# A change to a kernel

A Trainium2 kernel in raw Bass for eight cores. Each change is traced through the code before it is run; then its result is given, and at the end why.

## The inputs

From the reference program:

~~~python
D_MODEL = 1024
BATCH = 8
SEQ = 2048
DEPTH = 2
MIX_WIDTH = D_MODEL // 2
RET_HEADS = 4
RET_V_DIM = MIX_WIDTH // RET_HEADS
RET_QK_DIM = RET_V_DIM // 2
RET_CHUNK = 128
SC_WIDTH = MIX_WIDTH
SC_KERNEL = 3
CF_WIDTH = MIX_WIDTH
CF_KERNEL = 31
N_BRANCH = 3
D_FF = int(round(8 * D_MODEL / 3 / 256)) * 256
FFN_KERNEL = 3
ROPE_BASE = 10000.0
EPS = 1e-6
IN_SIZES = [RET_HEADS * RET_QK_DIM, RET_HEADS * RET_QK_DIM, MIX_WIDTH, MIX_WIDTH,
            SC_WIDTH, SC_WIDTH, SC_WIDTH, CF_WIDTH, CF_WIDTH, N_BRANCH * D_MODEL]
IN_WIDTH = sum(IN_SIZES)
def setup_inputs(seed: int = 0) -> dict:
    key = jax.random.key(seed)
    ks = jax.random.split(key, 20)
    f32 = jnp.float32
    def w(k, shape, fan_in):
        return jax.random.normal(k, shape, f32) * (fan_in ** -0.5)
    def gain(k, shape):
        return 1.0 + 0.02 * jax.random.normal(k, shape, f32)
    def small(k, shape):
        return 0.01 * jax.random.normal(k, shape, f32)
    L = DEPTH
    return {
        "x": jax.random.normal(ks[0], (BATCH, SEQ, D_MODEL), f32),
        "norm_mix_pre": gain(ks[1], (L, D_MODEL)),
        "norm_mix_post": gain(ks[2], (L, D_MODEL)),
        "norm_ffn_pre": gain(ks[3], (L, D_MODEL)),
        "norm_ffn_post": gain(ks[4], (L, D_MODEL)),
        "w_in": w(ks[5], (L, D_MODEL, IN_WIDTH), D_MODEL),
        "w_ret_out": w(ks[6], (L, MIX_WIDTH, D_MODEL), MIX_WIDTH),
        "sc_conv_w": w(ks[7], (L, SC_KERNEL, SC_WIDTH), SC_KERNEL),
        "w_sc_out": w(ks[8], (L, SC_WIDTH, D_MODEL), SC_WIDTH),
        "cf_conv_w": w(ks[9], (L, CF_KERNEL, CF_WIDTH), CF_KERNEL),
        "cf_conv_b": small(ks[10], (L, CF_WIDTH)),
        "cf_ln_g": gain(ks[11], (L, CF_WIDTH)),
        "cf_ln_b": small(ks[12], (L, CF_WIDTH)),
        "w_cf_out": w(ks[13], (L, CF_WIDTH, D_MODEL), CF_WIDTH),
        "w_o": w(ks[14], (L, D_MODEL, D_MODEL), D_MODEL),
        "w_up": w(ks[15], (L, D_MODEL, 2 * D_FF), D_MODEL),
        "ffn_conv_w": w(ks[16], (L, FFN_KERNEL, 2 * D_FF), FFN_KERNEL),
        "w_down": w(ks[17], (L, D_FF, D_MODEL), D_FF),
    }
~~~

## The kernel

This version passes the check below. Parts that the changes do not touch are left out, as marked.

~~~python
import numpy as np
import concourse.bass as bass
import concourse.mybir as mybir
from concourse.bass_utils import run_bass_kernel_spmd
F32 = mybir.dt.float32
BF16 = mybir.dt.bfloat16
AF = mybir.ActivationFunctionType
ALU = mybir.AluOpType
D = 1024
SEQ = 2048
NL = 2
NFF = 22
# ... lines 13 to 18 left out
C_ID, C_DM, C_XI, C_ZS, C_GC, C_DL = 0, 128, 640, 896, 1152, 1154
NCST = 1186
# ... lines 21 to 37 left out
def prep_layer_stream(inp, l):
# ... lines 39 to 44 left out
    for j in range(4):
        s = slice(j * 128, (j + 1) * 128)
# ... lines 47 to 51 left out
    for f in range(8):
        s = slice(f * 128, (f + 1) * 128)
# ... lines 54 to 60 left out
    for j in range(NFF):
        s = slice(j * 128, (j + 1) * 128)
# ... lines 63 to 90 left out
def make_consts():
    cst = np.zeros((128, NCST), np.float64)
    cst[:, C_ID:C_ID + 128] = np.eye(128)
    cst[:, C_DL:C_DL + 32] = np.tile(0.5 * np.eye(32), (4, 1))
# ... lines 95 to 97 left out
    for h in range(4):
        dm = np.where(c >= m, gam[h] ** np.maximum(c - m, 0), 0.0) * 0.125
        sl_ = [0, 2, 1, 3][h]
        cst[:, C_DM + sl_ * 128:C_DM + (sl_ + 1) * 128] = dm
        cst[:, C_ZS + h * 64:C_ZS + (h + 1) * 64] = (0.125 * gam[h] ** (127 - np.arange(128)))[:, None]
    p = np.arange(128)
    for ch in range(2):
        hh = ch * 2 + p // 64
        xi = gam[hh][:, None] ** (np.arange(128)[None, :] + 1.0)
        cst[:, C_XI + ch * 128:C_XI + (ch + 1) * 128] = xi
        cst[:, C_GC + ch] = gam[hh] ** 128
# ... lines 109 to 113 left out
    return cst.astype(np.float32), rope.astype(np.float32)
class Sem:
    def __init__(self, nc, name):
        self.name = name
        self.h = nc.alloc_semaphore(name=name)
        self.n = 0
        self.at = {}
    def inc(self, key, by=1):
        self.n += by
        self.at[key] = self.n
        return by
    def note(self, key):
        self.at[key] = self.n
    def count(self, key):
        return self.at.get(key, 0)
class Sketch:
    def wait_ge(self, *a):
        return self
    def then_inc(self, *a):
        return self
# ... lines 134 to 141 left out
    def wait_ge(self, sem, key):
        v = sem.count(key)
        if self.past.get(sem.name, 0) < v:
            self.past[sem.name] = v
            self.e.wait_ge(sem.h, v)
# ... lines 147 to 155 left out
    def take(self, key, sem, freed_key, n=1, at=None):
# ... lines 157 to 165 left out
def build():
# ... lines 167 to 172 left out
    cst_d = nc.dram_tensor("cst", [128, NCST], F32, kind="ExternalInput").ap()
# ... lines 174 to 178 left out
    CST = nc.alloc_sbuf_tensor("CST", [128, NCST], F32)
# ... lines 180 to 208 left out
    QT, KT, QXT = place(24, [2, 1024], BF16), place(28, [2, 1024], BF16), place(32, [2, 1024], BF16)
    ROPE = [place(66, [2, 512], F32), place(36, [2, 512], F32)]
    PR, PX = [place(40 + 4 * i, [2, 512], F32) for i in range(2)], [place(8 + 4 * i, [2, 512], F32) for i in range(2)]
# ... lines 212 to 237 left out
    top = 0
    for i, (s, name) in enumerate(stream):
        size = 2 * offs[name][1] * offs[name][2]
        if top + size > RING_B:
            top = 0
        lies.append((top, top + size))
        over.append(max([j for j in range(i) if lies[j][0] < top + size and lies[j][1] > top], default=-1))
        top += size
    def ring(s, name):
        lo, hi = lies[block_no[(s, name)]]
        return RING[:, lo // 2:hi // 2].rearrange("p (k n) -> p k n", n=offs[name][2])
    def before(s, i):
        return (s, i - 1) if i > 0 else (s - 2, 7)
    with nc.cleanup_on_exit():
        id_in, cst_in, pv_in, wd_in = Sem(nc, "id_in"), Sem(nc, "cst_in"), Sem(nc, "pv_in"), Sem(nc, "wd_in")
        gpost_in, gpre_in = Sem(nc, "gpost_in"), Sem(nc, "gpre_in")
        x_in = [Sem(nc, "x_in%d" % i) for i in range(8)]
        rope_in = [Sem(nc, "rope_in%d" % i) for i in range(2)]
        ring_in = [Sem(nc, "ring_in%d" % i) for i in range(8)]
        out_sent = [Sem(nc, "out_sent%d" % i) for i in range(8)]
        sh_in = [Sem(nc, "sh_in%d" % i) for i in range(4)]
        px_in = [Sem(nc, "px_in%d" % i) for i in range(2)]
        pre_mm, qk_mm, ret_mm, sc_mm = Sem(nc, "pre_mm"), Sem(nc, "qk_mm"), Sem(nc, "ret_mm"), Sem(nc, "sc_mm")
        cf_mm, ln_mm, mrg_mm, y_mm, up_mm = Sem(nc, "cf_mm"), Sem(nc, "ln_mm"), Sem(nc, "mrg_mm"), Sem(nc, "y_mm"), Sem(nc, "up_mm")
        pre_act, qk_act, ret_act, sc_act, cf_act = Sem(nc, "pre_act"), Sem(nc, "qk_act"), Sem(nc, "ret_act"), Sem(nc, "sc_act"), Sem(nc, "cf_act")
        ln_pool, ln_act, mrg_act, post_act, up_act = Sem(nc, "ln_pool"), Sem(nc, "ln_act"), Sem(nc, "mrg_act"), Sem(nc, "post_act"), Sem(nc, "up_act")
        cst_dve = Sem(nc, "cst_dve")
        pre_dve, qk_dve, ret_dve, sc_dve = Sem(nc, "pre_dve"), Sem(nc, "qk_dve"), Sem(nc, "ret_dve"), Sem(nc, "sc_dve")
        cf_dve, ln_dve, mrg_dve, post_dve = Sem(nc, "cf_dve"), Sem(nc, "ln_dve"), Sem(nc, "mrg_dve"), Sem(nc, "post_dve")
        up_dve = Sem(nc, "up_dve")
        qk_pool, pre_pool, post_pool, ret_pool, up_pool = Sem(nc, "qk_pool"), Sem(nc, "pre_pool"), Sem(nc, "post_pool"), Sem(nc, "ret_pool"), Sem(nc, "up_pool")
        sems = [id_in, cst_in, pv_in, wd_in, gpost_in, gpre_in, *x_in, *rope_in, *ring_in, *out_sent, *sh_in, *px_in,
                pre_mm, qk_mm, ret_mm, sc_mm, cf_mm, ln_mm, mrg_mm, y_mm, up_mm,
                pre_act, qk_act, ret_act, sc_act, cf_act, ln_act, mrg_act, post_act, up_act,
                cst_dve, pre_dve, qk_dve, ret_dve, sc_dve, cf_dve, ln_dve, mrg_dve, post_dve, up_dve,
                qk_pool, pre_pool, post_pool, ret_pool, up_pool, ln_pool]
        banks = Banks((cst_in, "none"))
        def bank(key):
            return PS[:, banks.at[key], :]
        def pair(key):
            b = banks.at[key]
            return PS[:, b:b + 2, :].rearrange("p a b -> p (a b)")
        def bank_b(key):
            return PS[:, banks.at[key], :].bitcast(BF16)[:, 0:512]
        def bank_w(key):
            return PS[:, banks.at[key], :].bitcast(BF16)
        HS = [0, 2, 1, 3]
        def tensor_prog(pe):
            def block_ready(s, name):
                i = block_no[(s, name)]
                pe.wait_ge(ring_in[i % 8], i)
            def ht_ready(s, sub, t):
                pe.wait_ge(pre_act, (s, sub, t, "ht"))
            def transposes(s, sub, t, spare=None):
                k = (s, sub, t)
                if spare is None:
                    b, free = banks.take(("tr",) + k, pre_act, k + ("ht",))
                    pe.wait_ge(*free)
                else:
                    banks.at[("tr",) + k] = spare
                pe.wait_ge(pre_dve, k + ("hn",))
                for kc in range(8):
                    tr = pe.e.transpose(out=bank_w(("tr",) + k)[:, kc * 128:(kc + 1) * 128], in_=HN[sub][t % 2][:, kc * 128:(kc + 1) * 128],
                                        identity=IDB[:])
                tr.then_inc(pre_mm.h, pre_mm.inc(k))
            def qk(s, which, pt):
                W = ring(s, which)
                block_ready(s, which)
                ht_ready(s, "m", pt * 4 + 3)
                key = (s, which, pt)
# ... lines 308 to 315 left out
                if pt == 1:
                    qk_mm.note(("block", block_no[(s, which)]))
            def ret_vg(s, i):
                tok = slice(i * 128, (i + 1) * 128)
# ... lines 320 to 334 left out
            def ret_scores(s, i):
                tok = slice(i * 128, (i + 1) * 128)
# ... lines 337 to 340 left out
                for c in range(2):
                    t = pe.e.transpose(out=bank_b(("kt",) + k)[:, c * 128:(c + 1) * 128], in_=KT[:, c, tok], identity=IDB[:])
# ... lines 343 to 347 left out
                for h in range(4):
                    o = HS[h]
                    rows = slice((h % 2) * 64, (h % 2) * 64 + 64)
                    t = pe.e.matmul(bank(("s%d" % (o // 2),) + k)[:, (o % 2) * 128:(o % 2) * 128 + 128],
                                    lhsT=KT[rows, h // 2, tok], rhs=QT[rows, h // 2, tok], start=True, stop=True)
                t.then_inc(ret_mm.h, ret_mm.inc(k + ("s",)))
            def ret_out(s, i):
                l, hf = s % 2, s // 2
                n = hf * 8 + i
                tok = slice(i * 128, (i + 1) * 128)
# ... lines 358 to 365 left out
                for p in range(2):
# ... lines 367 to 369 left out
                    for h in (2 * p, 2 * p + 1):
                        cols = slice((h % 2) * 128, (h % 2) * 128 + 128)
                        t = pe.e.matmul(out[:, cols], lhsT=SMK[i % 2][:, HS[h] * 128:(HS[h] + 1) * 128],
# ... lines 373 to 384 left out
                b, free = banks.take(("at",) + k, ret_act, k + ("art",))
                pe.wait_ge(*free)
                pe.wait_ge(ret_dve, k + ("aa",))
                for k4 in range(4):
                    t = pe.e.transpose(out=bank_b(("at",) + k)[:, k4 * 128:(k4 + 1) * 128],
                                       in_=AA[i % 2][:, k4 * 128:(k4 + 1) * 128], identity=IDB[:])
                t.then_inc(ret_mm.h, ret_mm.inc(k + ("at",)))
            def ret(s):
                banks.size = 6
                for i in range(8):
                    ret_vg(s, i)
                    if i == 0:
                        cf_front(s, 0, 1)
                        cf_front(s, 1, 0)
                    ret_scores(s, i)
                    if i == 0:
                        qk(s, "k", 1)
                    elif i == 1:
                        qk(s, "q", 1)
                    if 1 <= i <= 5:
                        cf_front(s, (i + 2) // 2, i % 2)
                    elif i >= 6:
                        cf_conv(s, i - 6)
                    ret_out(s, i)
                    if i >= 1:
                        ret_tail(s, i - 1)
# ... lines 411 to 418 stand in the diff
                block_ready(s, "sc%d" % j)
                for pt in range(2):
                    for c in range(3):
                        key = (s, j, pt, c)
                        b, free = banks.take(("sc",) + key, sc_dve if c == 2 else sc_act, key)
                        pe.wait_ge(*free)
                        for kc in range(8):
                            t = pe.e.matmul(PS[:, b, :], lhsT=W[:, kc, c * 128:(c + 1) * 128],
                                            rhs=HT[:, kc, pt * 512:(pt + 1) * 512], start=kc == 0, stop=kc == 7)
                        t.then_inc(sc_mm.h, sc_mm.inc(key))
                sc_mm.note(("block", block_no[(s, "sc%d" % j)]))
            def sc_tail(s, j):
                for pt in range(2):
                    key = (s, j, pt, "u")
                    b, free = banks.take(("sc",) + key, sc_dve, key)
                    pe.wait_ge(*free)
                    pe.wait_ge(sc_dve, (s, j, 1, 2))
                    for t3 in range(3):
                        t = pe.e.matmul(PS[:, b, :], lhsT=DGS[j % 2][:, t3, :], rhs=PJ[j % 2][:, pt * 512 + t3:pt * 512 + t3 + 512],
                                        start=t3 == 0, stop=t3 == 2)
                    t.then_inc(sc_mm.h, sc_mm.inc(key))
            def sc(s):
                sc_front(s, 0)
                for j in range(4):
                    if j < 3:
                        sc_front(s, j + 1)
# ... lines 445 to 462 left out
            def cf_conv(s, j):
                for pt in range(2):
                    key = (s, j, pt, "u")
                    b, free = banks.take(("cf",) + key, cf_act, (s, j, pt, "csq"))
                    pe.wait_ge(*free)
                    pe.wait_ge(sh_in[j], s)
                    pe.wait_ge(cf_dve, (s, "wt", j))
                    for p in range(8):
                        for c in range(4):
                            t = pe.e.matmul(PS[c * 32:(c + 1) * 32, b, :], lhsT=WT[:, j, c * 8 + p, :],
                                            rhs=SH[j][:, c, pt * 512 + 4 * p:pt * 512 + 4 * p + 512], start=p == 0, stop=p == 7)
                    t.then_inc(cf_mm.h, cf_mm.inc(key))
# ... lines 475 to 485 left out
            def merge(s):
                AB = [ART, AST, ACFT]
                for f in range(8):
# ... lines 489 to 492 left out
                    for pt in range(2):
                        sl = slice(pt * 512, (pt + 1) * 512)
                        for br in range(3):
# ... lines 496 to 506 left out
                            elif br == 1:
# ... lines 508 to 576 left out
            def down(s):
                for t in range(8):
# ... lines 579 to 587 left out
                    for h, kc in order:
                        pe.wait_ge(up_pool, (s, max(kc, NFF - 2)))
# ... lines 590 to 614 left out
        def scalar_prog(act):
# ... lines 616 to 650 left out
            def qk(s, which, pt):
                key = (s, which, pt)
                b = banks.at[("qk",) + key]
                act.wait_ge(qk_mm, key)
                if pt == 1:
                    act.wait_ge(qk_dve, (s, "rope", which, 0))
                act.e.activation(out=PR[0 if which == "k" else 1], in_=PS[:, b:b + 2, :], func=AF.Copy).then_inc(qk_act.h, qk_act.inc(key))
# ... lines 658 to 695 left out
            def cf_conv(s, j):
                l = s % 2
                bias = PV[:, l, PV_CFB + j:PV_CFB + j + 1]
                act.wait_ge(pv_in, "pv")
                for pt in range(2):
                    key = (s, j, pt)
                    sl = slice(pt * 512, (pt + 1) * 512)
                    act.wait_ge(cf_mm, key + ("u",))
                    act.e.activation(out=CB[j][:, sl], in_=bank(("cf",) + key + ("u",)), func=AF.Identity, bias=bias
                                     ).then_inc(cf_act.h, cf_act.inc(key + ("cb",)))
                    act.e.activation(out=CSQ[j][:, sl], in_=bank(("cf",) + key + ("u",)), func=AF.Square, bias=bias
                                     ).then_inc(cf_act.h, cf_act.inc(key + ("csq",)))
# ... lines 708 to 716 left out
            def ln_silu(s, j):
                l = s % 2
                act.wait_ge(ln_pool, (s, j))
# ... lines 720 to 729 left out
            def up(s):
                l, hf = s % 2, s // 2
                for j in range(NFF):
                    for gv, col in ((0, PV_FGW), (1, PV_FVW)):
                        key = (s, j, gv)
                        act.wait_ge(up_mm, key)
                        act.wait_ge(up_pool, (s, j - 2))
# ... lines 737 to 744 left out
                square_x((0, "m", t))
                if 1 <= t <= 4:
                    evict((0, "m", t - 1))
            for s in range(NS):
                qk(s, "k", 0)
                if s == 0:
                    evict((s, "m", 4))
                qk(s, "q", 0)
                evict((s, "m", 6 if s > 0 else 5))
                cf_front(s, 0, 0)
                for t in range(7 if s > 0 else 6, 8):
                    evict((s, "m", t))
                for i in range(8):
                    ret_front(s, i)
                    if i == 0:
                        cf_front(s, 0, 1)
                        cf_front(s, 1, 0)
                        qk(s, "k", 1)
                    else:
                        ret_norm(s, i - 1)
                    if i == 1:
                        qk(s, "q", 1)
                    if 1 <= i <= 5:
                        cf_front(s, (i + 2) // 2, i % 2)
                    elif i >= 6:
                        cf_conv(s, i - 6)
                    if i >= 1:
# ... lines 772 to 779 stand in the diff
                for j in range(4):
                    if j < 3:
                        sc_front(s, j + 1)
                    ln_silu(s, j)
                merge(s)
                boundary(s, "f", LAG["m"])
                up(s)
                boundary(s + 1, "m", LAG["f"])
        def vector_prog(dve):
            def post_gain(k):
                s, sub, t = k
                dve.wait_ge(gpost_in, (s, sub))
                dve.wait_ge(y_mm, k)
                dve.wait_ge(post_act, k)
                dve.e.tensor_tensor(out=PN[sub][t % 2], in0=pair(("y",) + k), in1=GPOST[:], op=ALU.mult
                                    ).then_inc(post_dve.h, post_dve.inc(k + ("t",)))
            def post_add(k):
                s, sub, t = k
                dve.wait_ge(post_pool, k)
                dve.wait_ge(post_dve, k + ("t",))
                dve.e.scalar_tensor_tensor(out=X[:, t, :], in0=PN[sub][t % 2], scalar=NRM[:, 1, t:t + 1], in1=X[:, t, :],
                                           op0=ALU.mult, op1=ALU.add).then_inc(post_dve.h, post_dve.inc(k + ("x",)))
            def pre(k):
                s, sub, t = k
                dve.wait_ge(pre_pool, k)
                dve.wait_ge(gpre_in, (s, sub))
                dve.wait_ge(pre_mm, (s, sub, t - 2))
                dve.e.scalar_tensor_tensor(out=HN[sub][t % 2], in0=X[:, t, :], scalar=NRM[:, 3, t:t + 1], in1=GPRE[:],
                                           op0=ALU.mult, op1=ALU.mult).then_inc(pre_dve.h, pre_dve.inc(k + ("hn",)))
            def boundary(s, sub):
                for t in range(8):
                    post_gain((s, sub, t))
                    post_add((s, sub, t))
                    if s < NS and t >= 1:
                        pre((s, sub, t - 1))
                if s < NS:
                    pre((s, sub, 7))
            def cosine(s, which, pt):
                key = (s, which, pt)
                w = 0 if which == "k" else 1
                dve.wait_ge(rope_in[pt], s)
                dve.wait_ge(px_in[w], (s, pt))
                dve.e.tensor_tensor(out=PR[w], in0=PR[w], in1=ROPE[pt][:, 0, :].unsqueeze(1).to_broadcast([128, 2, 512]), op=ALU.mult
                                    ).then_inc(qk_dve.h, qk_dve.inc(key + (0,)))
            def sine(s, which, pt):
                key = (s, which, pt)
                w, dst = (0, KT) if which == "k" else (1, QT)
                cols = slice(pt * 512, (pt + 1) * 512)
                dve.wait_ge(rope_in[pt], s)
                dve.wait_ge(px_in[w], (s, pt))
                dve.e.tensor_tensor(out=PX[w], in0=PX[w], in1=ROPE[pt][:, 1, :].unsqueeze(1).to_broadcast([128, 2, 512]), op=ALU.mult
                                    ).then_inc(qk_dve.h, qk_dve.inc(key + (1,)))
                dve.wait_ge(qk_dve, key + (1,))
                if pt == 1:
                    dve.wait_ge(qk_pool, key)
                dve.e.tensor_tensor(out=dst[:, :, cols], in0=PR[w], in1=PX[w], op=ALU.add
                                    ).then_inc(qk_dve.h, qk_dve.inc((s, "rope", which, pt)))
            def decay(s, pt):
                cols = slice(pt * 512, (pt + 1) * 512)
                dve.wait_ge(cst_in, "cst")
                dve.wait_ge(qk_dve, (s, "rope", "q", pt))
                xi = CST[:, C_XI:C_XI + 256].rearrange("p (c n) -> p c n", n=128)
                dve.e.tensor_tensor(out=QXT[:, :, cols].rearrange("p c (r n) -> p c r n", n=128),
                                    in0=QT[:, :, cols].rearrange("p c (r n) -> p c r n", n=128),
                                    in1=xi.unsqueeze(2).to_broadcast([128, 2, 4, 128]), op=ALU.mult
                                    ).then_inc(qk_dve.h, qk_dve.inc((s, "qx", pt)))
            def ret_front(s, i):
                l, hf = s % 2, s // 2
                n = hf * 8 + i
                k = (s, i)
                dve.wait_ge(ret_mm, k + ("kt",))
                dve.wait_ge(ret_mm, (s, i - 2, "kv"))
                dve.e.tensor_tensor(out=KZ[i % 2], in0=bank_b(("kt",) + k)[:, 0:256], in1=zsfull, op=ALU.mult
                                    ).then_inc(ret_dve.h, ret_dve.inc(k + ("kz",)))
                dve.wait_ge(ret_mm, k + ("s",))
                dve.wait_ge(ret_mm, (s, i - 2, "o"))
                for ab in range(2):
                    dve.e.tensor_tensor(out=SMK[i % 2][:, ab * 256:(ab + 1) * 256], in0=bank(("s%d" % ab,) + k)[:, 0:256],
                                        in1=dmask[:, ab * 256:(ab + 1) * 256], op=ALU.mult
                                        ).then_inc(ret_dve.h, ret_dve.inc(k + ("sm%d" % ab,)))
            def ret_stats(s, i):
                k = (s, i)
                dve.wait_ge(ret_mm, k + ("o",))
                dve.wait_ge(ret_act, (s, i - 1, "on"))
                for h in range(4):
                    t = dve.e.bn_stats(out=SM[:, 40 + h * 6:46 + h * 6], in_=bank(("o",) + k)[:, h * 128:(h + 1) * 128])
                t.then_inc(ret_dve.h, ret_dve.inc(k + ("bst",)))
                dve.wait_ge(ret_dve, k + ("bst",))
                for h in range(4):
                    t = dve.e.bn_aggr(out=SM[:, 20 + h * 2:22 + h * 2], in_=SM[:, 40 + h * 6:46 + h * 6])
                t.then_inc(ret_dve.h, ret_dve.inc(k + ("mv",)))
            def ret_state(s, i):
                l, hf = s % 2, s // 2
                n = hf * 8 + i
                k = (s, i)
                if n < 15:
                    dve.wait_ge(ret_mm, k + ("kv",))
                    if i == 0:
                        dve.wait_ge(ret_dve, ("state", s))
                    else:
                        dve.wait_ge(ret_dve, (s, i - 1, "rb"))
                    for p in range(2):
                        for jj in range(2):
                            rows = slice(jj * 64, (jj + 1) * 64)
                            t = dve.e.scalar_tensor_tensor(
                                out=RS[rows, l, p, :], in0=RS[rows, l, p, :], scalar=CST[rows, C_GC + p:C_GC + p + 1],
                                in1=bank(("kv",) + k)[rows, p * 256 + jj * 128:p * 256 + (jj + 1) * 128], op0=ALU.mult, op1=ALU.add)
# ... lines 887 to 889 left out
                    for jj in range(2):
                        rows = slice(jj * 64, (jj + 1) * 64)
                        t = dve.e.tensor_copy(out=RB[rows, l, :, jj * 128:(jj + 1) * 128], in_=RS[rows, l])
                    t.then_inc(ret_dve.h, ret_dve.inc(k + ("rb",)))
            def ret_shift(s, i):
# ... lines 895 to 897 left out
                dve.wait_ge(ret_pool, k + ("rstd",))
                dve.e.scalar_tensor_tensor(out=SM[:, 12:16], in0=mv3[:, :, 0], scalar=-1.0, in1=SM[:, 4:8], op0=ALU.mult, op1=ALU.mult
                                           ).then_inc(ret_dve.h, ret_dve.inc(k + ("nmr",)))
            def ret_gate(s, i):
# ... lines 902 to 905 left out
                dve.e.tensor_tensor(out=AA[i % 2], in0=ON[i % 2], in1=SG[i % 2], op=ALU.mult).then_inc(ret_dve.h, ret_dve.inc(k + ("aa",)))
            def sc_front(s, j):
# ... lines 908 to 915 left out
                for t3 in range(3):
                    c = PV_SCW + j * 3 + t3
                    dve.e.tensor_scalar(out=DGS[j % 2][:, t3, :], in0=ident_f, scalar1=PV[:, l, c:c + 1], scalar2=None, op0=ALU.mult)
                for pt in range(2):
# ... lines 920 to 922 left out
                    dve.e.tensor_tensor(out=P[:, 2 + pt * 512:2 + (pt + 1) * 512], in0=bank(("sc",) + key + (2,)), in1=CX[pt], op=ALU.mult
# ... lines 924 to 926 left out
            def sc_tail(s, j):
                for pt in range(2):
# ... lines 929 to 931 left out
                    dve.e.tensor_tensor(out=AST[:, j, pt * 512:(pt + 1) * 512], in0=bank(("sc",) + key + ("u",)),
                                        in1=BJ[j % 2][:, pt * 512:(pt + 1) * 512], op=ALU.mult
                                        ).then_inc(sc_dve.h, sc_dve.inc(key + ("u",)))
            def cf_taps(s, first, last):
# ... lines 936 to 939 left out
                for j in range(first, last + 1):
                    w = PV[:, l, PV_CFW + j * 32:PV_CFW + (j + 1) * 32]
                    t = dve.e.tensor_tensor(out=WT[:, j], in0=CST[:, C_DL:C_DL + 32].unsqueeze(1).to_broadcast([128, 32, 32]),
                                            in1=w.unsqueeze(2).to_broadcast([128, 32, 32]), op=ALU.mult)
                t.then_inc(cf_dve.h, cf_dve.inc((s, "wt", last)))
            def cf_front(s, j, pt):
# ... lines 946 to 955 left out
                dve.e.scalar_tensor_tensor(out=G[:, j, 30 + pt * 512:30 + (pt + 1) * 512], in0=SB[pt], scalar=1.0, in1=bank(("cf",) + key + (0,)),
                                           op0=ALU.add, op1=ALU.mult).then_inc(cf_dve.h, cf_dve.inc(key))
# ... lines 958 to 970 left out
            def merge(s):
                for f in range(8):
                    for pt in range(2):
                        m = MM_[pt]
                        for br in range(3):
# ... lines 976 to 979 left out
                            dve.e.scalar_tensor_tensor(out=out, in0=SGM[br], scalar=1.0, in1=bank(("my",) + key), op0=ALU.add, op1=ALU.mult
# ... lines 981 to 984 left out
                            elif br == 2:
# ... lines 986 to 988 left out
            def halos(s):
# ... lines 990 to 994 left out
                dve.e.tensor_tensor(out=HC[:, :, :, 1], in0=h[:, :, :, 1], in1=w[:, :, :, 0], op=ALU.mult)
                dve.e.tensor_tensor(out=HC[:, :, :, 0], in0=h[:, :, :, 1], in1=w[:, :, :, 1], op=ALU.mult)
                dve.e.tensor_tensor(out=HCT[:], in0=h[:, :, :, 0], in1=w[:, :, :, 0], op=ALU.mult
# ... lines 998 to 1001 left out
            def up(s):
# ... lines 1003 to 1006 left out
                for j in range(NFF):
                    for gv, col in ((0, PV_FGW), (1, PV_FVW)):
                        key = (s, j, gv)
                        u, acc = pair(("up",) + key), ACC[j % 2][gv]
                        c = col + j * 3
                        dve.wait_ge(up_act, key)
                        dve.e.scalar_tensor_tensor(out=acc[:, 1:1024], in0=u[:, 0:1023], scalar=PV[:, l, c + 1:c + 2], in1=acc[:, 1:1024],
                                                   op0=ALU.mult, op1=ALU.add).then_inc(up_dve.h, up_dve.inc(key + (1,)))
                        dve.wait_ge(up_dve, key + (1,))
                        v = dve.e.scalar_tensor_tensor(out=acc[:, 2:1024], in0=u[:, 0:1022], scalar=PV[:, l, c:c + 1], in1=acc[:, 2:1024],
                                                       op0=ALU.mult, op1=ALU.add)
                        if hf == 1:
                            v.then_inc(up_dve.h, up_dve.inc(key + (0,)))
                            dve.wait_ge(up_dve, key + (0,))
                            v = dve.e.tensor_tensor(out=acc[:, 0:2], in0=acc[:, 0:2], in1=HC[:, gv, j, :], op=ALU.add)
                        v.then_inc(up_dve.h, up_dve.inc(key))
                up_dve.note(("halos", s))
            dve.e.memset(RS[:], 0.0)
            dve.e.memset(RB[:], 0.0).then_inc(ret_dve.h, ret_dve.inc(("state", 0)))
            ret_dve.note(("state", 1))
            dve.wait_ge(id_in, "id")
            dve.e.tensor_copy(out=IDB[:], in_=ident_f)
            dve.e.memset(ONEC[:], 1.0 / 512.0).then_inc(cst_dve.h, cst_dve.inc("idb"))
            for t in range(8):
                pre((0, "m", t))
            for s in range(NS):
                if s >= 2:
                    ret_dve.at[("state", s)] = ret_dve.count((s - 2, 7, "rb"))
                if s == 0:
                    cf_front(s, 0, 0)
                cosine(s, "k", 0)
                sine(s, "k", 0)
                if s > 0:
# ... lines 1040 to 1051 stand in the diff
                        cf_front(s, (i + 2) // 2, i % 2)
                    ret_stats(s, i)
                    ret_state(s, i)
                    ret_shift(s, i)
                    if i == 1:
                        sine(s, "k", 1)
                    elif i == 2:
                        sine(s, "q", 1)
                    elif i == 3:
                        decay(s, 1)
                        cf_taps(s, 0, 0)
                    elif i == 4:
                        cf_taps(s, 1, 1)
                        cf_taps(s, 2, 2)
                    elif i == 5:
                        cf_taps(s, 3, 3)
                ret_gate(s, 7)
                ln_var(s)
                sc_front(s, 0)
                for j in range(4):
                    if j < 3:
                        sc_front(s, j + 1)
                    ln_center(s, j)
                    sc_tail(s, j)
                merge(s)
                boundary(s, "f")
                up(s)
                boundary(s + 1, "m")
        def pool_prog(pool):
            loaded = [0]
            def used(i):
                name = stream[i][1]
                if name in ("q", "k"):
                    return qk_mm, ("block", i)
                if name in ("v", "g"):
                    return ret_mm, ("block", i)
                if name.startswith("sc"):
                    return sc_mm, ("block", i)
                if name.startswith("cf"):
                    return cf_mm, ("block", i)
                if name.startswith("gb"):
                    return mrg_mm, ("block", i)
                if name.startswith("wo"):
                    return y_mm, ("block", i)
                return up_mm, ("block", i)
# ... lines 1097 to 1102 left out
                if i >= 8:
                    pool.wait_ge(*used(i - 8))
                pool.e.dma_start(out=RING[:, lo // 2:hi // 2].rearrange("p (a b) -> p a b", b=512),
                                 in_=wst_d[s % 2, :, o:o + kc * n].rearrange("p (a b) -> p a b", b=512)
                                 ).then_inc(ring_in[i % 8].h, ring_in[i % 8].inc(i, 16))
            def load_after(done, most=99):
                while most > 0 and loaded[0] < len(stream) and max(over[loaded[0]], loaded[0] - 8) <= done:
                    load(loaded[0])
                    loaded[0] += 1
                    most -= 1
            def root(dst, src, n, sem, key, eps=EPS):
                pool.e.tensor_scalar(out=dst, in0=src, scalar1=eps, scalar2=None, op0=ALU.add).then_inc(sem.h, sem.inc(key + ("eps",)))
                pool.wait_ge(sem, key + ("eps",))
                pool.e.tensor_tensor(out=dst, in0=dst, in1=HALF[:, 0:n], op=ALU.pow).then_inc(sem.h, sem.inc(key))
            def root_y(k):
                t = k[2]
                pool.wait_ge(post_act, k)
                root(NRM[:, 1, t:t + 1], NRM[:, 0, t:t + 1], 1, post_pool, k, 4 * EPS if k[1] == "f" else EPS)
            def root_x(k):
                t = k[2]
                pool.wait_ge(pre_act, k + ("ss",))
                root(NRM[:, 3, t:t + 1], NRM[:, 2, t:t + 1], 1, pre_pool, k)
            def boundary(s, sub):
                for t in range(8):
                    root_y((s, sub, t))
                    if s < NS and t >= 1:
                        root_x((s, sub, t - 1))
                if s < NS:
                    root_x((s, sub, 7))
            def cosine(s, which, pt):
                w = 0 if which == "k" else 1
                pool.wait_ge(rope_in[pt], s)
                pool.wait_ge(px_in[w], (s, pt))
                pool.e.tensor_tensor(out=PR[w], in0=PR[w], in1=ROPE[pt][:, 0, :].unsqueeze(1).to_broadcast([128, 2, 512]), op=ALU.mult
                                     ).then_inc(qk_pool.h, qk_pool.inc((s, which, pt)))
# ... lines 1138 to 1146 stand in the diff
                    if i == 1:
                        load_after(block_no[(s, "k")])
                        cosine(s, "k", 1)
                    elif i == 2:
                        load_after(block_no[(s, "q")])
                        cosine(s, "q", 1)
                    pool.wait_ge(ret_dve, (s, i, "mv"))
                    root(SM[:, 4:8], SM[:, 20:28].rearrange("p (h t) -> p h t", t=2)[:, :, 1], 4, ret_pool, (s, i, "rstd"))
                for b in range(block_no[(s, "cf0")], block_no[(s, "cf3")] + 1):
                    load_after(b)
                for j in range(4):
                    load_after(block_no[(s, "sc%d" % j)])
                    pool.wait_ge(ln_dve, (s, "d", j))
                    pool.wait_ge(ln_act, (s, "rstd"))
                    pool.e.tensor_tensor(out=LNT[j % 2], in0=LNT[j % 2], in1=RSTD, op=ALU.mult).then_inc(ln_pool.h, ln_pool.inc((s, j)))
                for f in range(8):
                    load_after(block_no[(s, "gb%d" % f)])
                boundary(s, "f")
                load_after(block_no[(s, "wo1")])
                for j in range(NFF):
                    if j > 0:
                        load_after(block_no[(s, "up%d" % (j - 1))])
                    if j in WD_AT:
                        c = WD_AT.index(j)
                        o = offs["wd%d" % c][0]
                        pool.wait_ge(y_mm, ("block", block_no[(s, "wo1")]))
                        pool.e.dma_start(out=WD[:, 2 * c:2 * c + 2, :].rearrange("p k (a b) -> p (k a) b", b=512),
                                         in_=wst_d[s % 2, :, o:o + 2048].rearrange("p (a b) -> p a b", b=512)
                                         ).then_inc(wd_in.h, wd_in.inc((s, c), 16))
                    pool.wait_ge(up_act, (s, j, "s"))
                    pool.wait_ge(up_dve, (s, j, 1))
                    pool.e.tensor_tensor(out=ACTT[:, j, :], in0=ACC[j % 2][1], in1=ACC[j % 2][0], op=ALU.mult
                                         ).then_inc(up_pool.h, up_pool.inc((s, j)))
                load_after(block_no[(s, "up%d" % (NFF - 1))])
                boundary(s + 1, "m")
        def sync_prog(sp):
# ... lines 1183 to 1191 left out
                    sp.e.dma_start(out=GPOST[:], in_=gbc_d[(s - 1) % 2, 3]).then_inc(gpost_in.h, gpost_in.inc((s, sub), 16))
                if s < NS:
                    sp.e.dma_start(out=GPRE[:], in_=gbc_d[s % 2, 0]).then_inc(gpre_in.h, gpre_in.inc((s, sub), 16))
            def rope(s, pt):
                c = s // 2 * 1024 + pt * 512
                sp.e.dma_start(out=ROPE[pt], in_=rope_d[:, :, c:c + 512].rearrange("t p n -> p t n")
                               ).then_inc(rope_in[pt].h, rope_in[pt].inc(s, 16))
            x_load(0, 0)
            gains(0, "m")
            sp.e.dma_start(out=ident_f, in_=cst_d[:, C_ID:C_ID + 128]).then_inc(id_in.h, id_in.inc("id", 16))
            for t in range(1, 4):
                x_load(0, t)
            rope(0, 0)
            for t in range(4, 8):
                x_load(0, t)
            def exchange(s, which, pt):
                w = 0 if which == "k" else 1
                sp.wait_ge(qk_act, (s, which, pt))
                for r in range(4):
                    sp.e.dma_start(out=PX[w][(r ^ 1) * 32:(r ^ 1) * 32 + 32], in_=PR[w][r * 32:(r + 1) * 32]
                                   ).then_inc(px_in[w].h, px_in[w].inc((s, pt), 16))
            for s in range(NS):
                exchange(s, "k", 0)
                exchange(s, "q", 0)
                if s == 0:
                    sp.e.dma_start(out=CST[:, C_DM:], in_=cst_d[:, C_DM:]).then_inc(cst_in.h, cst_in.inc("cst", 16))
# ... lines 1218 to 1226 stand in the diff
                    sp.wait_ge(cf_dve, (s, j, "gh"))
                    for d in range(4):
                        for c in range(4):
                            sp.e.dma_start(out=SH[j][d * 32:(d + 1) * 32, c, :], in_=G[c * 32:(c + 1) * 32, j, d:d + 1052]
                                           ).then_inc(sh_in[j].h, sh_in[j].inc(s, 16))
                sp.wait_ge(pre_dve, (s, "f", 7, "hn"))
                gains(s + 1, "m")
                if s % 2 == 1:
                    for t in range(8):
                        n = s // 2 * 8 + t
                        sp.wait_ge(post_dve, (s + 1, "m", t, "x"))
                        sp.e.dma_start(out=out_d[n * 128:(n + 1) * 128, :], in_=X[:, t, :]).then_inc(out_sent[t].h, out_sent[t].inc(s, 16))
                        if s + 1 < NS:
                            sp.wait_ge(out_sent[t], s)
                            x_load(s + 1, t)
                if s + 1 < NS:
                    sp.wait_ge(y_mm, ("down", s))
                    rope(s + 1, 0)
                    rope(s + 1, 1)
            for t in range(8):
                sp.wait_ge(out_sent[t], NS - 1)
        for prog in (tensor_prog, scalar_prog, vector_prog, pool_prog, sync_prog):
            prog(Eng(Sketch()))
        for s in sems:
            s.n = 0
            nc.gpsimd.sem_clear(s.h)
# ... lines 1253 to 1271 left out
def kernel(**inputs):
# ... lines 1273 to 1280 left out
    cst, rope = make_consts()
    nc = build()
    in_maps = [{"x": np.ascontiguousarray(x[b]), "wst": wst, "pv": pv, "gbc": gbc, "cst": cst, "rope": rope} for b in range(B)]
    res = run_bass_kernel_spmd(nc, in_maps, core_ids=list(range(B)))
    return np.stack([np.asarray(r["out"], np.float32) for r in res.results], axis=0)
~~~

## The check

Each version is built for the chip and then run in the instruction-level simulator with its race detector on. The run must end, and the outputs must be finite and agree with the reference within bounds. A version can fail by a data race, a semaphore race, a deadlock, NaN or inf, wrong values, a read of memory that it has not written, or a refusal by the build. The simulator fills memory that was never written with NaN and refuses most reads of bytes that still belong to an earlier tile.

## Change 1, to the kernel above

~~~diff
--- before.py
+++ after.py
@@ -411,8 +411,8 @@
                 for name in ("v", "g"):
                     ret_mm.note(("block", block_no[(s, name)]))
                 cf_conv(s, 2)
+                cf_conv(s, 3)
                 ret_tail(s, 7)
-                cf_conv(s, 3)
                 banks.size = 8
             def sc_front(s, j):
                 W = ring(s, "sc%d" % j)
@@ -772,8 +772,8 @@
                         ret_tail(s, i - 1)
                 ret_norm(s, 7)
                 cf_conv(s, 2)
+                cf_conv(s, 3)
                 ret_tail(s, 7)
-                cf_conv(s, 3)
                 ln_mean(s)
                 sc_front(s, 0)
                 ln_root(s)
@@ -1040,12 +1040,13 @@
                     cf_front(s, 0, 0)
                 cosine(s, "q", 0)
                 sine(s, "q", 0)
-                decay(s, 0)
                 for i in range(8):
                     if i == 0:
                         cf_front(s, 0, 1)
                         cf_front(s, 1, 0)
                     ret_front(s, i)
+                    if i == 0:
+                        decay(s, 0)
                     if i >= 1:
                         ret_gate(s, i - 1)
                     if 1 <= i <= 5:
@@ -1138,9 +1139,9 @@
             pool.e.memset(HALF[:], -0.5).then_inc(ret_pool.h, ret_pool.inc("half"))
             pool.wait_ge(ret_pool, "half")
             for t in range(8):
-                if t == 0 or t >= 2:
+                root_x((0, "m", t))
+                if t < 6:
                     load_after(-1, 1)
-                root_x((0, "m", t))
             load_after(-1)
             for s in range(NS):
                 for i in range(8):
@@ -1218,9 +1219,8 @@
                     rope(0, 1)
                     sp.e.dma_start(out=PV[:], in_=pv_d).then_inc(pv_in.h, pv_in.inc("pv", 16))
                 for j in range(4):
-                    if j == 1:
-                        exchange(s, "k", 1)
-                        exchange(s, "q", 1)
+                    if j < 2:
+                        exchange(s, ("k", "q")[j], 1)
                     if j == 2:
                         sp.wait_ge(pre_dve, (s, "m", 7, "hn"))
                         gains(s, "f")
~~~

### Trace

1. The hunks in order.
 - Tensor `ret`: `cf_conv(s, 3)` moves ahead of `ret_tail(s, 7)`, touching the bank rotation (`banks.size` 6), `cf_mm`, `ret_mm`.
 - Scalar: the same swap, touching `cf_act`, `ret_act`.
 - Vector: `decay(s, 0)` moves from before the `i` loop to after `ret_front(s, 0)`, touching QXT, QT, CST, `qk_dve`, `cst_in`.
 - Pool preamble: `root_x` now precedes each single `load_after(-1, 1)`, with six such loads in place of seven.
 - Sync: `exchange(s, "k", 1)` moves to j=0; the q exchange stays at j=1. PX, PR, `px_in`, `sh_in`.

2. Tensor and Scalar swap. Could the two queues disagree? Tensor now runs conv 2, conv 3, tail 7; Scalar runs norm 7, conv 2, conv 3, tail 7. Conv 3 needs `sh_in[3]` and `(s, "wt", 3)`. The tap product comes from `cf_taps(s, 3, 3)` at i=5, and the last G part from `cf_front(s, 3, 1)`, also at i=5 since (5+2)//2=3 and 5%2=1. Neither depends on `ret_tail(s, 7)`. Banks: both calls still precede `banks.size = 8`, and each take waits for its own free key. The body of `take` is left out, but any holder from round 7's "o" is read by `ret_norm(s, 7)`, ahead of conv 2 on Scalar. No cycle shows.

3. Vector, first trip, s=0. The removed call carries three things: the QXT write, the wait on rope q 0, and `dve.wait_ge(cst_in, "cst")`.
 - Old DVE order: cosine q, sine q, decay (waits for `cst_in`), two `cf_front`, `ret_front(0, 0)`.
 - New order: cosine q, sine q, two `cf_front`, `ret_front(0, 0)`, and only then decay with its wait.

4. Does `ret_front` read CST? It uses `in1=zsfull` and `in1=dmask[:, ab * 256:(ab + 1) * 256]`. The host table puts these at `C_ZS` and `C_DM`; the views' definitions are left out, but no printed instruction copies them elsewhere, so they are taken as slices of CST. Those bytes are written by `sp.e.dma_start(out=CST[:, C_DM:], ...).then_inc(cst_in.h, ...)`, issued by sync after `exchange(s, "q", 0)`. `id_in` covers only the identity columns.

5. Is there another order from that DMA to `ret_front(0, 0)`? Its printed waits are `ret_mm` "kt", `ret_mm` "s", and keys of i-2, which count 0 at i=0.
 - Earlier on DVE, among others: `id_in`, `gpre_in`, `rope_in[0]`, and `px_in` for k and q. The last `px_in[1]` wait proves the exchange DMAs landed, but the CST DMA is issued after them on another semaphore. The Trainium skill's DMA page says DMAs from one issuer are not ordered by completion, and that only the full count shows a DMA's data landed.
 - Via Tensor: kt and scores need KT, QT and IDB. The initial bank token is `(cst_in, "none")`, a key never incremented, so `count` gives 0 and no wait.
 - Lines 946 to 955 of DVE `cf_front` are left out; its printed operands are SB, G and PSUM, none in CST. No printed line closes the order.
 So the KZ and SMK multiplications read CST unordered with its DMA write. The new `decay` wait comes after them and cannot protect them. For s≥1 the earlier wait covers it.

6. Would timing turn this into a read of unwritten memory first? The DMA moves 128 × 1058 × 4 = 541,696 bytes. By the skill's fit of about 2 µs + bytes/436e3, that is about 3.2 µs. DVE meanwhile has `sine` and two `cf_front`, and Tensor must produce scores, so the bytes probably arrive in time. The missing edge remains whatever the timing.

7. Other questions on decay. QXT is consumed in `ret_out`; its wait is in left-out lines. If `ret_scores` itself waited on "qx", DVE would block in `ret_front` and deadlock; `ret_scores`' printed inputs are KT, QT and IDB only, so nothing indicates that. QT columns 0:512 are not rewritten before decay.

8. Pool preamble. `root_x((0, "m", t))` needs only Scalar's `square_x`; Scalar evicts t=0..3 after squares 1..4 and reaches `qk` after square 7. No ring block is needed before that. The final `load_after(-1)` issues whatever remains of the initial blocks, in the same order. Safe.

9. Sync. The k exchange waits for `qk_act (s, "k", 1)`, which Scalar issues at i=0 after waiting for `(s, "rope", "k", 0)`, so PX[0]'s last reader is finished. Pool's `cosine(s, "k", 1)` at i=1 can pass its `px_in` wait sooner. The q exchange waits behind the SH[0] transfers and "gh" of j=0, produced around i=0 on DVE, before Pool's i=2 use. No cycle.

10. Weighing: the one solid fault is the lost `cst_in` ordering ahead of `ret_front(0, 0)`. The race detector should report a DVE read of CST against the DMA write. A read of bytes not yet written is possible but less likely to be met first; a hidden wait in left-out lines is the main chance of a pass. Forecast: a data race.

Verdict before the run: it fails with a data race (chance of passing: 7 in 100).

### Result

The version failed with a data race.

~~~text
RaceCondition: Single-core race (core 0)
READ(CST) without proper synchronization with prior op WRITE(CST) that updates cst_in to 16, but this READ only waited on cst_in >= 0. The prior op is SDMA packets on HWDGE queue of SP (qSPDynamicHW) engines 0,1,2,3,4,5,6,7,8,9,10,11,12,13,14,15 (#19 on engine 0).
Prior Instruction I-20594 :  SP DMACopy out=[dt.float32@CST_set+128:[[1186, 128], [1, 1058]]] in=[dt.float32@cst_set+128:[[1186, 128], [1, 1058]]] queue=qSPDynamicHW mode=Copy oob_is_err=True cce_op=AluOpType.bypass single_packet=False ant_dge_precooked=True  update:S[cst_in]+=16
Current Instruction I-15497 : DVE TensorTensor out=[dt.bfloat16@arena_set+28672:[[53760, 128], [1, 256]]] in=[dt.bfloat16@PS_set+3072:[[8192, 128], [1, 256]], dt.float32@CST_set+896:[[1186, 128], [1, 256]]] op=AluOpType.mult  update:S[ret_dve]++1
~~~

## Trying a fix

Steps 3 to 5 found this fault. I-15497 is the KZ product, its CST operand at 896 = `C_ZS`; I-20594 writes columns 128 to 1185 and raises `cst_in` to 16, while DVE waited for 0. The SMK product has the same gap, so one wait ahead of both is needed.

~~~diff
--- before.py
+++ after.py
@@ -848,4 +848,5 @@
                 n = hf * 8 + i
                 k = (s, i)
+                dve.wait_ge(cst_in, "cst")
                 dve.wait_ge(ret_mm, k + ("kt",))
                 dve.wait_ge(ret_mm, (s, i - 2, "kv"))
~~~

DVE now waits for the full `cst_in` count of 16 before its KZ and SMK products, and the moved `decay` follows in the same queue. Sync issues the CST transfer before it needs any product of `ret_front`, so no cycle arises. The main risk is a wait on "qx" in the left-out lines of `ret_scores`, which the first race would have hidden and which would deadlock; a pass is likelier. Chance of passing: 87 in 100.

The patched version passed the check.

The pass confirms that DVE's wait for 16 closes the reported race and that no second fault was behind it in the check; the patched version was not run on a chip. The patch cures the fault. Both products come after the wait, and no moved call is put back. The same wait directly before `for i in range(8):` in `vector_prog` would also do, but would hold the `cf_front` calls at i=0. No hunk was tested alone. The guess at a "qx" wait in left-out lines of `ret_scores` did not come true.

## Why change 1 failed

The deciding rule, from the Trainium skill's DMA page, is that only the full count shows that a DMA's data has landed. Before the change, `decay(s, 0)` ran ahead of the loop, and its `dve.wait_ge(cst_in, "cst")` protected every later DVE read of the table. A chip is exposed too, since with a late load the products would take whatever bytes lay in `CST` before as mask or scale values; how often that happens was not measured.

The trace in hindsight. The forecast of a data race was right. Steps 3 to 5 decided it and hold: the old and new DVE order, the `C_ZS` and `C_DM` reads, and the search for another edge.

Step 4 took `zsfull` as a slice of CST with its definition left out; the operand in the message settles that. Step 5's doubt about the left-out lines of `cf_front` is settled by the wait level of 0. Step 6's guess on arrival time stays open, since the race is reported first.

Step 7's deadlock question is settled by the patched version: it keeps `decay(s, 0)` after `ret_front(s, 0)` and passed, so `ret_scores(s, 0)` does not wait for that product. The same pass bears out steps 2, 8 and 9, which found no fault in the other moves and leaned in part on left-out lines.

To carry over. When a call is moved later on its queue, list the waits inside it and check which instructions it now follows relied on them, especially for constants loaded once by a DMA.
